# A change to a kernel

A Trainium2 kernel in raw Bass. Each change is traced through the code before it is run; then its result is given, and at the end why.

## The inputs

From the reference program:

~~~python
D_MODEL = 1024
BATCH = 1
SEQ = 256
DEPTH = 2
MEM_LEN = 256
POOL_WIDTH = D_MODEL // 2
POOL_GROUPS = 4
POOL_WINDOWS = (2, 4, 8, 16)
POOL_GROUP_IN = POOL_WIDTH // POOL_GROUPS
POOL_GROUP_OUT = D_MODEL // POOL_GROUPS
CONV_WIDTH = D_MODEL // 2
CONV_KERNEL = 31
IN_COLS = POOL_WIDTH + 2 * CONV_WIDTH + 2 * D_MODEL
N_XHEADS = 4
XHEAD_DIM = D_MODEL // N_XHEADS
D_FF = 2816
N_EXPERTS = 8
TOP_K = 2
N_DENSE = (DEPTH + 1) // 2
N_MOE = DEPTH // 2
EPS = 1e-6
kernel_name = "hybrid_pool_conformer_xattn_moe_trunk"
_drawn_inputs = setup_inputs
def setup_inputs(seed: int = 0) -> dict:
    key = jax.random.key(seed)
    ks = iter(jax.random.split(key, 32))
    f32 = jnp.float32
    def w(shape, fan_in):
        return jax.random.normal(next(ks), shape, f32) * (fan_in ** -0.5)
    def gain(shape):
        return 1.0 + 0.01 * jax.random.normal(next(ks), shape, f32)
    def bias(shape):
        return 0.01 * jax.random.normal(next(ks), shape, f32)
    return {
        "x": jax.random.normal(next(ks), (BATCH, SEQ, D_MODEL), f32),
        "mem": jax.random.normal(next(ks), (BATCH, MEM_LEN, D_MODEL), f32),
        "g_mix": gain((DEPTH, D_MODEL)),
        "w_in": w((DEPTH, D_MODEL, IN_COLS), D_MODEL),
        "w_pool": w((DEPTH, POOL_GROUPS, POOL_GROUP_IN, POOL_GROUP_OUT), POOL_GROUP_IN),
        "pool_scale": 1.0 + 0.02 * jax.random.normal(next(ks), (DEPTH, D_MODEL), f32),
        "w_dw": w((DEPTH, CONV_KERNEL, 1, CONV_WIDTH), CONV_KERNEL),
        "b_dw": bias((DEPTH, CONV_WIDTH)),
        "conv_ln_g": gain((DEPTH, CONV_WIDTH)),
        "conv_ln_b": bias((DEPTH, CONV_WIDTH)),
        "w_conv_out": w((DEPTH, CONV_WIDTH, D_MODEL), CONV_WIDTH),
        "w_mix_out": w((DEPTH, D_MODEL, D_MODEL), D_MODEL),
        "g_xattn": gain((DEPTH, D_MODEL)),
        "g_mem": gain((DEPTH, D_MODEL)),
        "w_xq": w((DEPTH, D_MODEL, D_MODEL), D_MODEL),
        "w_xkv": w((DEPTH, D_MODEL, 2 * D_MODEL), D_MODEL),
        "w_xo": w((DEPTH, D_MODEL, D_MODEL), D_MODEL),
        "g_ffn": gain((DEPTH, D_MODEL)),
        "w_ffn_gu": w((N_DENSE, D_MODEL, 2 * D_FF), D_MODEL),
        "w_ffn_down": w((N_DENSE, D_FF, D_MODEL), D_FF),
        "w_router": w((N_MOE, D_MODEL, N_EXPERTS), D_MODEL),
        "b_router": bias((N_MOE, N_EXPERTS)),
        "w_moe_gu": w((N_MOE, N_EXPERTS, D_MODEL, 2 * D_FF), D_MODEL),
        "w_moe_down": w((N_MOE, N_EXPERTS, D_FF, D_MODEL), D_FF),
        "g_final": gain((D_MODEL,)),
    }
def setup_inputs(seed=0):
    import zlib
    import numpy as np
    out = dict(_drawn_inputs(seed))
    spreads = {}
    factors = {'g_mix': 3.067,
     'conv_ln_g': 6.317,
     'conv_ln_b': 4.026,
     'g_xattn': 8.0,
     'g_mem': 8.0,
     'g_final': 185.002,
     'g_ffn': 8.0,
     'b_router': 64.0}
    for name, (base, spread) in spreads.items():
        noise = np.random.default_rng([zlib.crc32(name.encode()), seed]).standard_normal(out[name].shape)
        drawn = base * np.exp(spread * noise) if base else spread * noise
        out[name] = jnp.asarray(drawn.astype(out[name].dtype))
    for name, factor in factors.items():
        out[name] = (out[name] * factor).astype(out[name].dtype)
    return out
~~~

## The kernel

This version passes the check below. Parts that the changes do not touch are left out, as marked.

~~~python
import math
from contextlib import ExitStack
import concourse.bass as bass
from concourse import mybir
F32 = mybir.dt.float32
F32R = mybir.dt.float32r
I32 = mybir.dt.int32
ALU = mybir.AluOpType
ACT = mybir.ActivationFunctionType
X_AXIS = mybir.AxisListType.X
P = 128
EPS = 1e-6
UNIT = 2048
# ... lines 14 to 27 stand in the diff
        self.of = {}
        self.before = {}
# ... lines 30 to 34 left out
        self.before[label], self.last[bank] = self.last[bank], label
# ... lines 36 to 70 left out
def trunk(nc, x, mem, g_mix, w_in, w_pool, pool_scale, w_dw, b_dw, conv_ln_g, conv_ln_b, w_conv_out,
# ... lines 72 to 74 left out
    S = x.shape[1]
# ... lines 76 to 78 left out
    CC = CW // P
# ... lines 80 to 92 left out
    NA = len(units)
    index = {u: n for n, u in enumerate(units)}
    MW = [1024, 1024, 512, 256]
# ... lines 96 to 103 left out
    NM = len(moe)
# ... lines 105 to 132 left out
        elif kind in ("mix", "xo") and j % 2 == 0:
# ... lines 134 to 208 left out
    with ExitStack() as ctx:
# ... lines 210 to 215 left out
        def share(*users):
            made = []
            for tensors in users:
                with ExitStack() as scope:
                    made += [scope.enter_context(nc.sbuf_tensor(n, s, d)) for n, s, d in tensors]
            names, size = "_".join(t[0] for t in users[0]), max(
                sum(math.prod(s[1:]) for n, s, d in tensors) for tensors in users)
# ... lines 223 to 232 stand in the diff
            nonlocal at
            at += n
            assert at <= RING_M * UNIT
            return arena[:, at - n:at]
# ... lines 237 to 241 left out
        pTl = kTl
# ... lines 243 to 255 left out
        sgc = pu[:, :, PPAD:PPAD + S]
# ... lines 257 to 262 stand in the diff
            [("MH", [P, KC * S], F32R), ("ML", [P, KC * S], F32R)],
            [("hThm", [P, D], F32R), ("hTlm", [P, D], F32R), ("early0", [P, D], F32), ("early1", [P, D], F32)],
            [("xT", [P, KC, S], F32)])
        SH, SL, ysb, sgm, yh, yl, upper_r, ones_r = share(
# ... lines 267 to 270 left out
        hTh, hTl, fin_gain = share([("hTh", [P, 2, S], F32R), ("hTl", [P, 2, S], F32R)],
# ... lines 272 to 348 left out
        hi_ready, lo_ready, unit_used = sem("hi_ready"), sem("lo_ready"), sem("unit_used")
# ... lines 350 to 396 left out
        def upto(turn, each, first):
            return turn * each + first
# ... lines 399 to 434 left out
        for i in range(NM):
# ... lines 436 to 438 left out
        def through(n):
            label = last_result(*units[n])
            return full(label) if label else (unit_used, used_at[n])
        def mthrough(i, turn):
            off, label = i // NM, moe_result(i % NM)
            if label:
# ... lines 445 to 450 stand in the diff
        views = ((pu, 0), (s1, 0), (s2, 1), (s1, 0), (s2, 1))
# ... lines 452 to 550 left out
        def width(n):
            return 1024 if n < NA and units[n][0] == "wpool" else UNIT
        block = ctx.enter_context(nc.Block())
        @block.sync
        def _(sp):
            sp.dma_start(xs[:, 0, :], x[0].rearrange("(t p) d -> p t d", p=P)[:, 0]).then_inc(x_in[0], 16)
            sp.dma_start(rows[0:DEPTH * KC, 0, :], g_mix.rearrange("l (k p) -> (l k) p", p=P)).then_inc(gmix_in, 16)
            sp.dma_start(wdst("a", 0)[:, 0:4], wsrc(*units[0])[:, 0:4]).then_inc(first_half, 16)
            sp.dma_start(wdst("a", 0)[:, 4:8], wsrc(*units[0])[:, 4:8]).then_inc(raw_landed[0], 16)
            sp.dma_start(wdst("b", 1), wsrc(*units[1])).then_inc(raw_landed[1], 16)
            r = DEPTH * KC
            for src in (g_xattn, g_mem, g_ffn, pool_scale, b_dw, conv_ln_g, conv_ln_b):
                v = src.rearrange("l (k p) -> (l k) p", p=P)
                sp.dma_start(rows[r:r + v.shape[0], 0, :], v).then_inc(rows_in, 16)
# ... lines 565 to 567 left out
            sp.dma_start(brow[:, :], b_router).then_inc(rows_in, 16)
            for n, (kind, L, j) in list(enumerate(units))[2:]:
                if n == 3:
                    sp.dma_start(mem_in, mem[0].rearrange("(t p) d -> p t d", p=P)).then_inc(mem_in_s, 16)
                if n >= RING_A:
                    sp.wait_ge(lo_ready, n - RING_A + 1)
                dst, src = wdst(kind, n % RING_A), wsrc(kind, L, j)
                if kind == "gu":
                    for s in range(2):
                        sp.dma_start(dst[:, :, s, :], src[:, :, s, :]).then_inc(raw_landed[n % RING_A], 16)
                else:
                    sp.dma_start(dst, src).then_inc(raw_landed[n % RING_A], 16)
            def load_expert_unit(e, i):
                kind, b, q = moe[i]
                s = i % RING_M
                if kind == "down":
                    w = w_moe_down[0].rearrange("e (b k p) n -> e b p k n", k=2, p=P)
                    src = w[bass.ds(e, 1), F0[b] // 256 + q].rearrange("o p k n -> (o p) k n")
                    sp.dma_start(wdst("down", s), src).then_inc(raw_landed[s], 16)
# ... lines 587 to 589 left out
                if kind == "gu":
                    ks = KC * 128 // fw
                    dst = raw[s].rearrange("p (k s f) -> p k s f", s=2, f=fw)
                    for h in range(2):
                        src = w[bass.ds(e, 1), :, ks * q:ks * q + ks, h, f0:f0 + fw].rearrange("o p k f -> (o p) k f")
                        sp.dma_start(dst[:, :, h, :], src).then_inc(raw_landed[s], 16)
                else:
                    h = 0 if kind == "g" else 1
                    src = w[bass.ds(e, 1), :, 2 * q:2 * q + 2, h, f0:f0 + fw].rearrange("o p k f -> (o p) k f")
                    sp.dma_start(raw[s].rearrange("p (k f) -> p k f", k=2), src).then_inc(raw_landed[s], 16)
            last_dense = {i: max(n for n in range(NA) if n % RING_A == i) for i in range(RING_A)}
            for i in (0, 3, 1, 4, 5, 2, *range(6, RING_M)):
                if i < RING_A:
                    sp.wait_ge(lo_ready, last_dense[i] + 1)
                elif i == RING_A:
                    sp.wait_ge(s_lo, CC * DEPTH)
                    sp.wait_ge(o_lo, 4 * DEPTH)
                load_expert_unit(0, i)
            def load_rows(e, turn, count=P):
                sp.wait_ge(g_lo, upto(turn, 2, 4))
                sp.dma_start(xg[0:count], xblock[bass.ds(e, 1), 0:count].rearrange("o p d -> (o p) d")
                             ).then_inc(xg_in, 16)
            def store_y(e, turn, count=P):
                sp.wait_ge(y_out, upto(turn, 2, 2))
                sp.dma_start(xblock[bass.ds(e, 1), 0:count].rearrange("o p d -> (o p) d"), ysb[0:count, :]
                             ).then_inc(y_stored, 16)
# ... lines 616 to 622 stand in the diff
                    load_rows(1, 0, rows_of(1))
            sp.wait_ge(order_ready, 1)
# ... lines 625 to 631 stand in the diff
                    if i == 22:
                        load_rows(turn + 1, turn, rows_of(turn + 1))
            sp.wait_ge(nit_ready, 1)
            n = sp.value_load(n_it[0:1, 0:1], min_val=NE - 1, max_val=2 * NE - 1)
# ... lines 636 to 649 stand in the diff
            sp.dma_start(fin_gain[:, :, :], g_final.rearrange("(o k p) -> o k p", o=1, p=P).to_broadcast([P, KC, P])
                         ).then_inc(gfin_in, 16)
            for r in range(1, 4):
                m, t = divmod(r, 2)
                sp.wait_ge(out_ready, r)
                sp.dma_start(out[0].rearrange("(t p) d -> p t d", p=P)[:, t, m * 512:m * 512 + 512],
                             xn[:, t, m * 512:m * 512 + 512]).then_inc(stored, 16)
            sp.wait_ge(stored, 4 * 16)
        LANDS = {"gu": 32}
        landed = [0] * RING_M
        dense_landed = []
        for n, (kind, L, j) in enumerate(units):
            landed[n % RING_A] += LANDS.get(kind, 16)
            dense_landed.append(landed[n % RING_A])
# ... lines 664 to 669 left out
        def _(pool):
# ... lines 671 to 838 left out
            pool.wait_ge(y_stored, upto(turn, 16, 16))
            pool.wait_ge(g_lo, upto(turn, 2, 4))
# ... lines 841 to 848 left out
        def _(act):
            a = nc.scalar
            def hi(n):
                if n >= NA:
                    i = n - NA
# ... lines 854 to 863 stand in the diff
                    ms = slice(m * 512, m * 512 + 512)
# ... lines 865 to 868 left out
            def norm_hi(kind, L, pieces=range(4)):
                N = norm_id(kind, L)
                for b in pieces:
                    act.wait_ge(*full(("norm", N, b)))
                    ps = bk(("norm", N, b))[:, :].rearrange("p (c s) -> p c s", c=2)
                    for c in range(2):
                        ins = a.activation(XH[:, 2 * b + c, :], ps[:, c, :], ACT.Copy,
# ... lines 876 to 890 left out
            def v_copies(L, m):
                for t in range(NT):
                    act.wait_ge(*full(("v", L, m, t)))
                    a.activation(v_sb[:, t, m * 512:m * 512 + 512], bk(("v", L, m, t))[:, :],
                                 ACT.Copy).then_inc(v_ready, 1)
# ... lines 896 to 902 left out
            def prob_hi(L, h):
                act.wait_ge(*full(("pT", L, h)))
                a.activation(pTh[:, 2 * h:2 * h + 2, :], bk(("pT", L, h))[:, :].rearrange("p (c s) -> p c s", c=2),
                             ACT.Copy).then_inc(p_hi, 1)
            def out_hi(L, h):
                act.wait_ge(*full(("pv", L, h)))
                a.activation(XH[:, 2 * h:2 * h + 2, :], bk(("pv", L, h))[:, :].rearrange("p (c s) -> p c s", c=2),
                             ACT.Copy).then_inc(o_hi, 1)
            def k_copy(L, j):
                act.wait_ge(*full(("k", L, j)))
                a.activation(kT[:, 2 * j:2 * j + 2, :], bk(("k", L, j))[:, :].rearrange("p (c s) -> p c s", c=2),
                             ACT.Copy).then_inc(kT_ready, 1)
            def copy_hi(out, in_, full_label, s):
                act.wait_ge(*full(full_label))
                a.activation(out, in_, ACT.Copy).then_inc(s, 1)
# ... lines 918 to 924 left out
            a.activation(WH[:, 0, 0:1024], raw[0][:, 0:1024], ACT.Copy).then_inc(hi_half, 1)
# ... lines 926 to 933 left out
            for n, (kind, L, j) in enumerate(units):
# ... lines 935 to 1044 left out
                if kind == "q":
                    act.wait_ge(*full(("q", L, j)))
                    a.activation(qTh[:, 2 * j:2 * j + 2, :],
                                 bk(("q", L, j))[:, :].rearrange("p (c s) -> p c s", c=2),
                                 ACT.Copy).then_inc(q_hi, 1)
# ... lines 1050 to 1065 left out
                if (kind, L, j) == ("xo", 1, 3):
# ... lines 1067 to 1069 left out
                    for t in range(NT):
                        a.activation(xn[:, t, :], xn[:, t, :], ACT.Copy, scale=rs[:, N, t:t + 1]).then_inc(xn_ready, 1)
# ... lines 1072 to 1080 left out
                if (kind, j) == ("gu", 2):
                    act.wait_ge(*full(("hT", L, 0)))
                    a.activation(hTh[:, :, :], bk(("hT", L, 0))[:, :].rearrange("p (c s) -> p c s", c=2),
                                 ACT.Copy).then_inc(hT_hi, 1)
                if kind == "down" and j < NB - 2:
                    act.wait_ge(*full(("hT", L, j + 1)))
                    a.activation(hTh[:, :, :], bk(("hT", L, j + 1))[:, :].rearrange("p (c s) -> p c s", c=2),
                                 ACT.Copy).then_inc(hT_hi, 1)
                if kind == "down" and j == NB - 2:
                    act.wait_ge(*full(("hT", L, j + 1)))
                    for t in range(NT):
                        if t:
                            act.wait_ge(hT_lo, NB)
                            act.wait_ge(*through(n))
                        ts = slice(t * P, t * P + P)
                        a.activation(hTh[:, :, ts],
                                     bk(("hT", L, j + 1))[:, :].rearrange("p (c s) -> p c s", c=2)[:, :, ts],
                                     ACT.Copy).then_inc(hT_hi, 1)
# ... lines 1099 to 1101 left out
            def gather_hi(banks, at_full):
                for b in banks:
                    act.wait_ge(*at_full(b))
                    for c in range(2):
                        ins = a.activation(XH[:, 2 * b + c, 0:P], gathered(b)[:, c, :], ACT.Copy,
                                           scale=gcol("ffn", 1, 2 * b + c))
                    ins.then_inc(g_hi, 1)
            gather_hi(range(4), lambda b: full(("gather", b)))
            act.wait_ge(route, ROUTE_DIFF)
# ... lines 1111 to 1116 stand in the diff
                act.wait_ge(*mfull(("rowsT", b), turn))
                w = HALF if light else P
                a.activation(XH[:, 4 * b:4 * b + 4, 0:w], rows_T(b)[:, :, 0:w], ACT.Copy).then_inc(g_hi, 1)
            def light_scalar(turn, nth):
                def hi_m(i):
# ... lines 1122 to 1129 stand in the diff
                def copy_u(b, h):
                    act.wait_ge(*mfull(("u", b, h), turn))
                    a.activation(early1[:, h * 512:h * 512 + 512], mbk(("u", b, h))[:, :], ACT.Copy).then_inc(half_copied, 1)
                def silu(b, h):
                    act.wait_ge(*folded("g", b, h, nth))
                    act.wait_ge(h_ready, upto(turn, MP, 2 * NB + before_block[b]))
                    w = min(MW[b], 512) // 2
                    a.activation(sgm[:, h * 512:h * 512 + w], mbk(("g", b, h))[:, 0:w], ACT.Silu).then_inc(silu_done, 1)
                def hT_hi_m(b):
                    for h in range(max(1, MW[b] // 512)):
# ... lines 1140 to 1174 stand in the diff
                    a.activation(early1[0:HALF, m * 512:m * 512 + 512], bank[3 + m][HALF:P, :], ACT.Copy
                                 ).then_inc(y_low, 1)
            def turn_scalar(turn, last, next_light=False):
                def hi_m(i):
                    if last and i >= NM:
                        return
# ... lines 1181 to 1188 stand in the diff
                    w = min(MW[b], 512)
                    a.activation(sgm[:, h * 512:h * 512 + w], mbk(("g", b, h))[:, 0:w], ACT.Silu).then_inc(silu_done, 1)
                def hT_hi_m(b):
                    for h in range(max(1, MW[b] // 512)):
                        act.wait_ge(*mfull(("hT", b, h), turn))
                        w = min(MW[b], 512)
# ... lines 1195 to 1202 stand in the diff
                        silu(b, 0)
                        silu(b, 1)
                    if kind == "gu" and q == MW[b] // 128 - 1:
                        silu(b, 0)
                    if (kind, b, q) == ("down", MB - 2, 0):
                        hT_hi_m(MB - 1)
                        if last:
                            act.wait_ge(*mfull(("rowsT", 0), turn))
                            a.activation(PT, bank[ROWS_BANK[0]][:, 0:S].rearrange("p (t s) -> p t s", t=NT),
                                         ACT.Copy).then_inc(PT_ready, 1)
# ... lines 1213 to 1216 left out
                    if (kind, b) == ("down", MB - 1):
                        act.wait_ge(y_stored, upto(turn, 16, 16))
                        for m in range(2):
                            act.wait_ge(*mfull(("y", m), turn))
                            if last:
                                a.activation(yh[:, m, :], bank[3 + m][:, :], ACT.Copy).then_inc(y_hi, 1)
# ... lines 1223 to 1229 stand in the diff
                else:
# ... lines 1231 to 1233 left out
            with act.Fori(LOOP_FROM, n) as it:
                act.wait_ge(tab_ready, it - (LOOP_FROM - 1))
                a.activation(cnts[:, 3:4], cnts[:, 2:3], ACT.Silu).then_inc(tab_ready, 1)
                turn_scalar(it, False)
# ... lines 1238 to 1242 left out
            a.activation(xn[:, 0, ms], xs[:, 0, ms], ACT.Copy, scale=rs[:, norm_id("final", 0), 0:1]
# ... lines 1244 to 1247 left out
        def _(dve):
            v = nc.vector
            dve.wait_ge(c_cnt0, 1 + CC)
# ... lines 1251 to 1266 stand in the diff
                                       ALU.add).then_inc(var_ready, 1)
# ... lines 1268 to 1282 left out
            def mix_lo(L, b):
# ... lines 1284 to 1287 left out
                v.scalar_tensor_tensor(XL[:, 0, :], bk(("norm", N, 0))[:, 0:S], gcol("mix", L, 0),
                                       XH[:, 0, :].bitcast(F32), ALU.mult, ALU.subtract).then_inc(first_lo, 1)
                dve.wait_ge(ht_hi, 4 * N + 1)
                v.scalar_tensor_tensor(XL[:, 1, :], bk(("chunk1", L))[:, 0:S], gcol("mix", L, 1),
                                       XH[:, 1, :].bitcast(F32), ALU.mult, ALU.subtract).then_inc(ht_lo, 1)
# ... lines 1293 to 1315 left out
            def query_lo(L, j):
                dve.wait_ge(q_hi, 4 * L + j + 1)
                b = bk(("q", L, j))[:, :].rearrange("p (c s) -> p c s", c=2)
                v.tensor_tensor((SH, SL)[j // 2][:, 2 * (j % 2):2 * (j % 2) + 2, :], b,
                                qTh[:, 2 * j:2 * j + 2, :].bitcast(F32), ALU.subtract).then_inc(qT_ready, 1)
            def prob_lo(L, h):
                dve.wait_ge(p_hi, 4 * L + h + 1)
                b = bk(("pT", L, h))[:, :].rearrange("p (c s) -> p c s", c=2)
                v.tensor_tensor(pTl[:, 2 * h:2 * h + 2, :], b, pTh[:, 2 * h:2 * h + 2, :].bitcast(F32),
                                ALU.subtract).then_inc(pT_ready, 1)
# ... lines 1326 to 1630 left out
            def gather_lo(banks, want):
                for b in banks:
                    dve.wait_ge(g_hi, want(b))
                    for c in range(2):
                        kk = 2 * b + c
                        ins = v.scalar_tensor_tensor(XL[:, kk, 0:P], gathered(b)[:, c, :], gcol("ffn", 1, kk),
                                                     XH[:, kk, 0:P].bitcast(F32), ALU.mult, ALU.subtract)
                    ins.then_inc(g_lo, 1)
            gather_lo((0, 1), lambda b: b + 1)
            gather_lo((2,), lambda b: b + 1)
# ... lines 1641 to 1646 stand in the diff
            dve.wait_ge(gate_pair, 1)
            v.tensor_tensor(m12[:, 7, :], m12[:, 3, :], m12[:, 6, :], ALU.mult).then_inc(gate_pair, 1)
            def rows_lo(b, turn, light):
                dve.wait_ge(g_hi, upto(turn, 2, 4 + b + 1))
                if light:
                    v.tensor_tensor(XH[:, 4 * b:4 * b + 4, HALF:P], rows_T(b)[:, :, 0:HALF],
                                    XH[:, 4 * b:4 * b + 4, 0:HALF].bitcast(F32), ALU.subtract).then_inc(g_lo, 1)
                else:
                    v.tensor_tensor(XL[:, 4 * b:4 * b + 4, 0:P], rows_T(b),
                                    XH[:, 4 * b:4 * b + 4, 0:P].bitcast(F32),
                                    ALU.subtract).then_inc(g_lo, 1)
# ... lines 1658 to 1665 stand in the diff
                    up = mbk(("g", b, h))[:, w:2 * w] if b == MB - 1 else mbk(("u", b, h))[:, 0:w]
                    dve.wait_ge(silu_done, upto(turn, MP, 2 * NB + piece[b, h] + 1))
                    dve.wait_ge(*folded("u", b, h, nth))
                    v.tensor_tensor(hhm[:, hs], sgm[:, hs], up, ALU.mult).then_inc(h_ready, 1)
                def hT_lo_m(b):
                    for h in range(max(1, MW[b] // 512)):
                        dve.wait_ge(hT_hi, upto(turn, MP, NB + 1 + piece[b, h] + 1))
                        ch = chunk_halves(b, h)
# ... lines 1674 to 1697 stand in the diff
                    ms = slice(m * 512, m * 512 + 512)
                    v.tensor_tensor(ysb[0:HALF, ms], bank[3 + m][0:HALF, :], early1[0:HALF, ms], ALU.add
                                    ).then_inc(y_out, 1)
            def turn_vector(turn, last, next_light=False):
                def lo_m(i):
# ... lines 1703 to 1710 stand in the diff
                        dve.wait_ge(hT_hi, upto(turn, MP, NB + 1 + piece[b, h] + 1))
                        v.tensor_tensor(hTlm[:, hs], mbk(("hT", b, h))[:, 0:min(MW[b], 512)], hThm[:, hs].bitcast(F32),
                                        ALU.subtract).then_inc(hT_lo, 1)
                def gated(b, h, label, up):
                    hs = slice(h * 512, h * 512 + min(MW[b], 512))
                    dve.wait_ge(silu_done, upto(turn, MP, 2 * NB + piece[b, h] + 1))
                    dve.wait_ge(*mfull(label, turn))
                    v.tensor_tensor(hhm[:, hs], sgm[:, hs], up, ALU.mult).then_inc(h_ready, 1)
                def add_early(p):
# ... lines 1720 to 1724 left out
                    if j >= NT:
                        dve.wait_ge(early_add, p - 2 * NT + 1)
# ... lines 1727 to 1734 stand in the diff
                        for h in range(2):
# ... lines 1736 to 1756 left out
                    if last and (kind, b) == ("down", MB - 1):
                        for m in range(2):
# ... lines 1759 to 1765 stand in the diff
                else:
# ... lines 1767 to 1769 left out
            with dve.Fori(LOOP_FROM, n) as it:
                turn_vector(it, False)
# ... lines 1772 to 1794 left out
        def _(pe):
# ... lines 1796 to 1806 left out
            def split(n):
                pe.wait_ge(lo_ready, n + 1)
# ... lines 1809 to 1863 left out
            def feature_major(n, label, right_h, right_l, k_chunks, cols, ready=None):
                wh, wl = split(n)
                wh = wh.rearrange("p (k n) -> p k n", k=k_chunks)
                wl = wl.rearrange("p (k n) -> p k n", k=k_chunks)
# ... lines 1868 to 1880 left out
            def k_part(n, c, chunks):
                wh, wl = split(n)
                wh = wh.rearrange("p (k n) -> p k n", k=KC)
                wl = wl.rearrange("p (k n) -> p k n", k=KC)
# ... lines 1885 to 1891 left out
            def first_unit(n, L):
                wh = WH[:, n % HL, :].rearrange("p (k n) -> p k n", k=KC)
                wl = WL[:, n % HL, :].rearrange("p (k n) -> p k n", k=KC)
# ... lines 1895 to 1904 left out
            def conv_out(n, L, j):
                wh, wl = split(n)
                wh = wh.rearrange("p (k n) -> p k n", k=CC)
                wl = wl.rearrange("p (k n) -> p k n", k=CC)
# ... lines 1909 to 1921 left out
            def q_part(L, j, c, chunks):
                wh, wl = split(index["q", L, j])
                wh = wh.rearrange("p (k n) -> p k n", k=KC)
                wl = wl.rearrange("p (k n) -> p k n", k=KC)
# ... lines 1926 to 1976 left out
            def token_major(n, kind, L, j, left_h, left_l, ready=None, between=None, router=False):
                wh, wl = split(n)
                wh = wh.rearrange("p (k n) -> p k n", k=4)
                wl = wl.rearrange("p (k n) -> p k n", k=4)
# ... lines 1981 to 2035 left out
            for n, (kind, L, j) in enumerate(units):
# ... lines 2037 to 2046 left out
                elif kind == "wpool":
                    pe.wait_ge(pooled_lo, 2 * L + 2)
                    wh, wl = split(n)
# ... lines 2050 to 2118 left out
                elif kind == "gu":
                    b = j // 2
                    wh, wl = split(n)
                    wh = wh.rearrange("p (k n) -> p k n", k=4)
                    wl = wl.rearrange("p (k n) -> p k n", k=4)
# ... lines 2124 to 2139 left out
                elif kind == "down":
# ... lines 2141 to 2150 left out
                    wh, wl = split(n)
                    wh = wh.rearrange("p (k n) -> p k n", k=2)
                    wl = wl.rearrange("p (k n) -> p k n", k=2)
# ... lines 2154 to 2220 left out
            def rows_m(b, turn):
                pe.wait_ge(xg_in, upto(turn, 16, 16))
# ... lines 2223 to 2227 left out
            def light_tensor(turn, nth):
# ... lines 2229 to 2244 left out
                def hT_m(b):
                    for h in range(max(1, MW[b] // 512)):
                        pe.wait_ge(h_ready, upto(turn, MP, 2 * NB + piece[b, h] + 1))
# ... lines 2248 to 2254 left out
                for i, (kind, b, q) in enumerate(moe):
                    if i == 0:
                        pe.wait_ge(g_lo, upto(turn, 2, 3))
                    if i == 2:
                        pe.wait_ge(g_lo, upto(turn, 2, 4))
# ... lines 2260 to 2266 stand in the diff
                                claim_m((kind, b, 0), turn)
                            claim_m((kind, b, 1), turn)
                        for k in range(2):
                            kk = 2 * q + k
                            for h in range(2):
                                o = k * 1024 + h * 512
                                ins = both(mbk((kind, b, h))[:, :], XH[:, kk, 0:P], wh[:, o:o + 512], wl[:, o:o + 512],
# ... lines 2274 to 2278 left out
                    elif kind == "gu":
# ... lines 2280 to 2298 left out
                    else:
                        wh = wh.rearrange("p (k n) -> p k n", k=2)
                        wl = wl.rearrange("p (k n) -> p k n", k=2)
                        opens, final = (b, q) == (0, 0), b == MB - 1
                        for m in range(2):
                            ps = claim_m(("y", m), turn) if opens else bank[3 + m]
                            ms = slice(m * 512, m * 512 + 512)
                            for k in range(2):
                                ks = slice((2 * q + k) * P, (2 * q + k) * P + P)
                                ins = both(ps[:, :], hThm[:, ks], wh[:, k, ms], wl[:, k, ms], opens and k == 0,
# ... lines 2309 to 2315 left out
                    if i in FOLD_G:
# ... lines 2317 to 2323 stand in the diff
                        rows_m(1, turn)
            def turn_tensor(turn, last, first=False):
                def hT_m(b):
                    for h in range(max(1, MW[b] // 512)):
                        pe.wait_ge(h_ready, upto(turn, MP, 2 * NB + piece[b, h] + 1))
# ... lines 2329 to 2333 left out
                for i, (kind, b, q) in enumerate(moe):
# ... lines 2335 to 2339 left out
                    if not first and i == 0:
                        pe.wait_ge(g_lo, upto(turn, 2, 3))
                    if not first and i == 2:
                        pe.wait_ge(g_lo, upto(turn, 2, 4))
# ... lines 2344 to 2350 stand in the diff
                                claim_m((kind, b, 0), turn)
                            claim_m((kind, b, 1), turn)
                        for k in range(2):
                            kk = 2 * q + k
                            for h in range(2):
                                o = k * 1024 + h * 512
                                ins = mm3(mbk((kind, b, h))[:, :], XH[:, kk, 0:P], XL[:, kk, 0:P], wh[:, o:o + 512],
                                          wl[:, o:o + 512], kk == 0, kk == KC - 1)
# ... lines 2359 to 2362 left out
                    elif kind == "gu":
# ... lines 2364 to 2382 left out
                    else:
                        wh = wh.rearrange("p (k n) -> p k n", k=2)
                        wl = wl.rearrange("p (k n) -> p k n", k=2)
# ... lines 2386 to 2450 left out
~~~

## The check

Each version is built for the chip and then run in the instruction-level simulator with its race detector on. The run must end, and the outputs must be finite and agree with the reference within bounds. A version can fail by a data race, a semaphore race, a deadlock, NaN or inf, wrong values, a read of memory that it has not written, or a refusal by the build. The simulator fills memory that was never written with NaN and refuses most reads of bytes that still belong to an earlier tile.

## Change 1, to the kernel above

~~~diff
--- before.py
+++ after.py
@@ -14,14 +14,15 @@
 RING_A = 4
 RING_M = 11
 HL = 3
+AHEAD = 4
 WARM = 7
 EARLY_AT = (13, 14, 17, 18, 21, 22, 25, 26)
 WARM_UP = (11, 7)
 HALF = P // 2
 LIGHT = (1, 3, 5)
 LOOP_FROM = 6
-FOLD_G = {5: (0, 0), 6: (0, 1), 13: (1, 0), 14: (1, 1), 25: (2, 0), 30: (3, 0)}
-FOLD_U = {9: (0, 0), 10: (0, 1), 17: (1, 0), 18: (1, 1), 26: (2, 0)}
+FOLD_G = {4: (0, 0), 5: (0, 1), 12: (1, 0), 13: (1, 1), 24: (2, 0), 30: (3, 0)}
+FOLD_U = {8: (0, 0), 9: (0, 1), 16: (1, 0), 17: (1, 1), 25: (2, 0)}
 class BankPlan:
     def __init__(self):
         self.used = [0] * 8
@@ -223,10 +224,12 @@
             sb("home_" + names, [P, size])
             return made
         QKV = RING_A * UNIT
-        _, qTh, _, kTl, vl, arena = share(
+        _, qTh, _, kTl, vl, arena, arena_r = share(
             [("below", [P, QKV], F32), ("qTh", [P, 8, S], F32R), ("between", [P, 8, S], F32), ("kTl", [P, 8, S], F32R),
              ("vl", [P, NT, D], F32R)],
-            [("arena", [P, RING_M * UNIT], F32)])
+            [("arena", [P, RING_M * UNIT], F32)],
+            [("arena_r", [P, RING_M * UNIT], F32R)])
+        low = [arena_r[:, s * UNIT:(s + 1) * UNIT] for s in range(RING_M)]
         raw = [arena[:, s * UNIT:(s + 1) * UNIT] for s in range(RING_M)]
         at = RING_A * UNIT
         def carve(n):
@@ -257,6 +260,11 @@
         rows = gate_b[:, 0:3 * P].rearrange("p (r n) -> p r n", r=3)
         WH = sb("WH", [P, HL, UNIT], F32R)
         WL = sb("WL", [P, HL, UNIT], F32R)
+        high = [t[:, (NA + j) % HL, :] for t, j in ((WH, 0), (WH, 1), (WL, 0), (WL, 1), (WH, 2), (WL, 2))]
+        def hi_of(i):
+            return high[i % RING_M % 6]
+        def lo_of(i):
+            return low[i % RING_M]
         xs = sb("xs", [P, NT, D])
         xn = sb("xn", [P, NT, D])
         MH, ML, hThm, hTlm, early0, early1, xT = share(
@@ -445,6 +453,10 @@
                 b, k = per.of[label]
                 return bank_full[b], upto(turn, per.used[b], off * per.used[b] + base[b] + k)
             return unit_used, upto(turn, used_per, off * used_per + used_base + moe_used[i % NM])
+        def slot_free(i, turn):
+            if i < 6 and isinstance(turn, int) and turn == 0:
+                return through(NA - 3 + (0, 1, 0, 1, 2, 2)[i])
+            return mthrough(i - (5 if i % RING_M < 5 else RING_M if i % RING_M == 5 else 6), turn)
         xn_b = xn[:, :, :].rearrange("p t d -> p (t d)")
         s1 = xn_b[:, 0:W1].rearrange("p (c s) -> p c s", c=CC)
         s2 = xn_b[:, W1:W1 + W2].rearrange("p (c s) -> p c s", c=CC - 1)
@@ -616,7 +628,7 @@
             def rows_of(turn):
                 return HALF if turn in LIGHT else P
             for i in range(RING_M, NM):
-                sp.wait_ge(lo_ready, NA + i - RING_M + 1)
+                sp.wait_ge(*mthrough(i - RING_M, 0))
                 load_expert_unit(0, i)
                 if i == 22:
                     sp.wait_ge(xrows_out, 2 * NT * 16)
@@ -625,7 +637,7 @@
             for turn in range(1, LOOP_FROM):
                 e = sp.value_load(order[0:1, turn:turn + 1], min_val=1, max_val=NE - 2)
                 for i in range(NM):
-                    sp.wait_ge(lo_ready, upto(turn, NM, NA + i - RING_M + 1))
+                    sp.wait_ge(*mthrough(i - RING_M, turn))
                     load_expert_unit(e, i)
                     if i == 14:
                         store_y(turn - 1, turn, rows_of(turn - 1))
@@ -636,14 +648,14 @@
             with sp.Fori(LOOP_FROM, n) as it:
                 e = sp.value_load(order[0:1, bass.ds(it, 1)], min_val=0, max_val=NE - 1)
                 for i in range(NM):
-                    sp.wait_ge(lo_ready, upto(it, NM, NA + i - RING_M + 1))
+                    sp.wait_ge(*mthrough(i - RING_M, it))
                     load_expert_unit(e, i)
                     if i == 14:
                         store_y(it - 1, it)
                     if i == 22:
                         load_rows(it + 1, it)
             for i in range(NM):
-                sp.wait_ge(lo_ready, upto(n, NM, NA + i - RING_M + 1))
+                sp.wait_ge(*mthrough(i - RING_M, n))
                 load_expert_unit(NE - 1, i)
                 if i == 14:
                     store_y(n - 1, n)
@@ -854,10 +866,13 @@
                     act.wait_ge(raw_landed[i % RING_M], landed_base[i % RING_M] + moe_landed[i])
                 else:
                     act.wait_ge(raw_landed[n % RING_A], dense_landed[n])
-                if n >= HL:
+                if n >= NA:
+                    act.wait_ge(*slot_free(i, 0))
+                elif n >= HL:
                     act.wait_ge(*through(n - HL))
-                s = raw[n % RING_A] if n < NA else raw[(n - NA) % RING_M]
-                a.activation(WH[:, n % HL, 0:width(n)], s[:, 0:width(n)], ACT.Copy).then_inc(hi_ready, 1)
+                s = raw[n % RING_A] if n < NA else raw[i % RING_M]
+                d = WH[:, n % HL, :] if n < NA else hi_of(i)
+                a.activation(d[:, 0:width(n)], s[:, 0:width(n)], ACT.Copy).then_inc(hi_ready, 1)
             def squares(N, src, pieces, ready):
                 for i, (m, t) in enumerate(pieces):
                     act.wait_ge(*ready(i, t))
@@ -1111,6 +1126,7 @@
             a.activation(m12[:, 3, :], m12[:, 2, :], ACT.Exp).then_inc(ex_ready, 1)
             act.wait_ge(zero_ready, 1)
             a.activation(cnts[:, 3:4], cnts[:, 2:3], ACT.Silu).then_inc(tab_ready, 1)
+            hi(NA + 3)
             act.sem_inc(y_out, 2)
             act.sem_inc(y_stored, 16)
             def rows_hi(b, turn, light):
@@ -1122,8 +1138,8 @@
                     s = (i % NM) % RING_M
                     extra = per_slot[s] if i >= NM else 0
                     act.wait_ge(raw_landed[s], upto(turn, per_slot[s], landed_base[s] + extra + moe_landed[i % NM]))
-                    act.wait_ge(*mthrough(i - HL, turn))
-                    a.activation(WH[:, (NA + i) % HL, :], raw[s], ACT.Copy).then_inc(hi_ready, 1)
+                    act.wait_ge(*slot_free(i, turn))
+                    a.activation(hi_of(i), raw[s], ACT.Copy).then_inc(hi_ready, 1)
                 def copy_g(b, h):
                     act.wait_ge(*mfull(("g", b, h), turn))
                     a.activation(early0[:, h * 512:h * 512 + 512], mbk(("g", b, h))[:, :], ACT.Copy).then_inc(half_copied, 1)
@@ -1140,35 +1156,33 @@
                         act.wait_ge(*mfull(("hT", b, h), turn))
                         a.activation(chunk_halves(b, h)[:, :, :, 0:HALF], hT_halves(b, h), ACT.Copy).then_inc(hT_hi, 1)
                 for i in range(NM):
-                    if i:
-                        hi_m(i + 2)
-                    if i in (4, 12):
+                    hi_m(i + AHEAD)
+                    if i in (3, 11):
                         copy_g(i // 8, 0)
                         copy_g(i // 8, 1)
-                    if i in (6, 14):
+                    if i in (4, 12):
                         silu(i // 8, 0)
+                    if i in (5, 13):
+                        silu(i // 8, 1)
                     if i in (7, 15):
-                        silu(i // 8, 1)
-                    if i in (8, 16):
-                        copy_u(i // 8 - 1, 0)
-                        copy_u(i // 8 - 1, 1)
-                    if i in (13, 21):
+                        copy_u(i // 8, 0)
+                        copy_u(i // 8, 1)
+                    if i in (12, 20):
                         hT_hi_m(i // 8 - 1)
-                    if i == 24:
+                    if i == 23:
                         copy_g(2, 0)
                         copy_u(2, 0)
-                    if i == 26:
+                    if i == 24:
                         silu(2, 0)
+                    if i == 28:
+                        hT_hi_m(2)
                     if i == 29:
-                        hT_hi_m(2)
-                    if i == 30:
                         copy_g(3, 0)
                     if i == 31:
                         silu(3, 0)
                         rows_hi(0, turn, False)
                         hT_hi_m(3)
                         rows_hi(1, turn, False)
-                hi_m(NM + 2)
                 act.wait_ge(*folded("u", 2, 0, nth))
                 for m in range(2):
                     act.wait_ge(*mfull(("y", m), turn))
@@ -1181,8 +1195,8 @@
                     s = (i % NM) % RING_M
                     extra = per_slot[s] if i >= NM else 0
                     act.wait_ge(raw_landed[s], upto(turn, per_slot[s], landed_base[s] + extra + moe_landed[i % NM]))
-                    act.wait_ge(*mthrough(i - HL, turn))
-                    a.activation(WH[:, (NA + i) % HL, :], raw[s], ACT.Copy).then_inc(hi_ready, 1)
+                    act.wait_ge(*slot_free(i, turn))
+                    a.activation(hi_of(i), raw[s], ACT.Copy).then_inc(hi_ready, 1)
                 def silu(b, h):
                     act.wait_ge(*mfull(("g", b, h), turn))
                     act.wait_ge(h_ready, upto(turn, MP, 2 * NB + before_block[b]))
@@ -1195,8 +1209,7 @@
                         a.activation(hThm[:, h * 512:h * 512 + w], mbk(("hT", b, h))[:, 0:w],
                                      ACT.Copy).then_inc(hT_hi, 1)
                 for i, (kind, b, q) in enumerate(moe):
-                    if i:
-                        hi_m(i + 2)
+                    hi_m(i + AHEAD)
                     if kind in ("g", "gu") and q == 0 and b >= 1:
                         hT_hi_m(b - 1)
                     if kind == "g" and q == 3:
@@ -1223,7 +1236,6 @@
                             else:
                                 a.activation(ysb[:, m * 512:m * 512 + 512], bank[3 + m][:, :],
                                              ACT.Copy).then_inc(y_out, 1)
-                hi_m(NM + 2)
             for turn in range(LOOP_FROM):
                 if turn in LIGHT:
                     light_scalar(turn, LIGHT.index(turn))
@@ -1251,16 +1263,19 @@
             v.reciprocal(icnt[:, :, :], m16[:, :, :]).then_inc(c_cnt, 1)
             def lo(n):
                 dve.wait_ge(hi_ready, n + 1)
-                s = raw[n % RING_A] if n < NA else raw[(n - NA) % RING_M]
-                w = width(n)
+                if n >= NA:
+                    i = n - NA
+                    v.tensor_tensor(lo_of(i), raw[i % RING_M], hi_of(i).bitcast(F32), ALU.subtract
+                                    ).then_inc(lo_ready, 1)
+                    return
+                s, w = raw[n % RING_A], width(n)
                 v.tensor_tensor(WL[:, n % HL, 0:w], s[:, 0:w], WH[:, n % HL, 0:w].bitcast(F32),
                                 ALU.subtract).then_inc(lo_ready, 1)
             def lo_expert(i, half):
                 if half == 0:
                     dve.wait_ge(hi_ready, NA + i + 1)
                 hs = slice(half * 1024, half * 1024 + 1024)
-                return v.tensor_tensor(WL[:, (NA + i) % HL, hs], raw[i][:, hs],
-                                       WH[:, (NA + i) % HL, hs].bitcast(F32), ALU.subtract)
+                return v.tensor_tensor(lo_of(i)[:, hs], raw[i][:, hs], hi_of(i)[:, hs].bitcast(F32), ALU.subtract)
             def norm_var(N):
                 dve.wait_ge(sq_done, 4 * N + 4)
                 v.scalar_tensor_tensor(vv[:, N, :], ss[:, N, :, 0], EPS, ss[:, N, :, 1], ALU.add,
@@ -1641,6 +1656,7 @@
             lo_expert(1, 1).then_inc(lo_ready, 1)
             gather_lo((3,), lambda b: b + 1)
             lo(NA + 2)
+            lo(NA + 3)
             dve.wait_ge(ex_ready, 1)
             link(v.tensor_scalar(m12[:, 6, :], m12[:, 3, :], 1.0, None, ALU.add))
             v.reciprocal(m12[:, 6, :], m12[:, 6, :]).then_inc(gate_pair, 1)
@@ -1658,8 +1674,8 @@
             def light_vector(turn, nth):
                 def lo_m(i):
                     dve.wait_ge(hi_ready, upto(turn, NM, NA + i + 1))
-                    v.tensor_tensor(WL[:, (NA + i) % HL, :], raw[(i % NM) % RING_M],
-                                    WH[:, (NA + i) % HL, :].bitcast(F32), ALU.subtract).then_inc(lo_ready, 1)
+                    v.tensor_tensor(lo_of(i), raw[i % RING_M], hi_of(i).bitcast(F32), ALU.subtract
+                                    ).then_inc(lo_ready, 1)
                 def gated(b, h):
                     w = min(MW[b], 512) // 2
                     hs = slice(h * 512, h * 512 + w)
@@ -1674,24 +1690,21 @@
                         v.tensor_tensor(ch[:, :, :, HALF:P], hT_halves(b, h), ch[:, :, :, 0:HALF].bitcast(F32),
                                         ALU.subtract).then_inc(hT_lo, 1)
                 for i in range(NM):
-                    if i:
-                        lo_m(i + 2)
-                    if i in (10, 18):
+                    lo_m(i + AHEAD)
+                    if i in (9, 17):
                         gated(i // 8 - 1, 0)
                         gated(i // 8 - 1, 1)
-                    if i in (13, 21):
+                    if i in (12, 20):
                         hT_lo_m(i // 8 - 1)
-                    if i == 27:
+                    if i == 25:
                         gated(2, 0)
                     if i == 28:
                         hT_lo_m(2)
-                    if i == 30:
+                    if i == 31:
                         gated(3, 0)
                         rows_lo(0, turn, False)
                         hT_lo_m(3)
-                    if i == 31:
                         rows_lo(1, turn, False)
-                lo_m(NM + 2)
                 dve.wait_ge(y_stored, upto(turn, 16, 16))
                 for m in range(2):
                     dve.wait_ge(y_low, 2 * nth + m + 1)
@@ -1703,8 +1716,8 @@
                     if last and i >= NM:
                         return
                     dve.wait_ge(hi_ready, upto(turn, NM, NA + i + 1))
-                    v.tensor_tensor(WL[:, (NA + i) % HL, :], raw[(i % NM) % RING_M],
-                                    WH[:, (NA + i) % HL, :].bitcast(F32), ALU.subtract).then_inc(lo_ready, 1)
+                    v.tensor_tensor(lo_of(i), raw[i % RING_M], hi_of(i).bitcast(F32), ALU.subtract
+                                    ).then_inc(lo_ready, 1)
                 def hT_lo_m(b):
                     for h in range(max(1, MW[b] // 512)):
                         hs = slice(h * 512, h * 512 + min(MW[b], 512))
@@ -1727,8 +1740,7 @@
                     v.scalar_tensor_tensor(xs[:, t, ms], early[j][:, ms], early_gate[:, j:j + 1], xs[:, t, ms],
                                            ALU.mult, ALU.add).then_inc(early_add, 1)
                 for i, (kind, b, q) in enumerate(moe):
-                    if i:
-                        lo_m(i + 2)
+                    lo_m(i + AHEAD)
                     if kind in ("g", "gu") and q == 0 and b >= 1:
                         hT_lo_m(b - 1)
                     if kind == "u" and q == 3:
@@ -1759,7 +1771,6 @@
                             dve.wait_ge(y_hi, m + 1)
                             v.tensor_tensor(yl[:, m, :], bank[3 + m][:, :], yh[:, m, :].bitcast(F32),
                                             ALU.subtract).then_inc(y_lo, 1)
-                lo_m(NM + 2)
             for turn in range(LOOP_FROM):
                 if turn in LIGHT:
                     light_vector(turn, LIGHT.index(turn))
@@ -2260,7 +2271,7 @@
                     if kind == "down" and q % 2 == 0:
                         pe.wait_ge(hT_lo, upto(turn, MP, NB + 1 + piece[b, q // 2] + 1))
                     pe.wait_ge(lo_ready, upto(turn, NM, NA + i + 1))
-                    wh, wl = WH[:, (NA + i) % HL, :], WL[:, (NA + i) % HL, :]
+                    wh, wl = hi_of(i), lo_of(i)
                     if kind in ("g", "u"):
                         if q == 0:
                             if b == 0:
@@ -2317,7 +2328,7 @@
                         fold("g", *FOLD_G[i])
                     if i in FOLD_U:
                         fold("u", *FOLD_U[i])
-                    if i in (12, 20, 28):
+                    if i in (11, 19, 27):
                         hT_m(i // 8 - 1)
                     if i == 31:
                         hT_m(3)
@@ -2344,7 +2355,7 @@
                     if kind == "down" and q % 2 == 0:
                         pe.wait_ge(hT_lo, upto(turn, MP, NB + 1 + piece[b, q // 2] + 1))
                     pe.wait_ge(lo_ready, upto(turn, NM, NA + i + 1))
-                    wh, wl = WH[:, (NA + i) % HL, :], WL[:, (NA + i) % HL, :]
+                    wh, wl = hi_of(i), lo_of(i)
                     if kind in ("g", "u"):
                         if q == 0:
                             if b == 0:
~~~

### Trace

1. Diff in order.
 - AHEAD=4. FOLD_G and FOLD_U keys move one unit earlier, except 30.
 - `arena_r`, an F32R alias of the arena; `low[s]` lies on the same bytes as `raw[s]`.
 - `high`: six slots from WH and WL; `hi_of`, `lo_of`, `slot_free`.
 - sync: expert reloads wait `mthrough(i - RING_M, …)` instead of `lo_ready`.
 - scalar: `hi`, `hi_m` write `hi_of(i)` after `slot_free`; `hi(NA + 3)` is added; light steps move; the final `hi_m(NM + 2)` goes.
 - vector: `lo`, `lo_expert`, `lo_m` write `lo_of(i)`; `lo(NA + 3)` is added; light steps move.
 - tensor: operands are `hi_of`, `lo_of`; light `hT_m` runs after 11, 19, 27.

2. Units per expert. Blocks 0 and 1 take 8 g/u units each; block 2 takes 4 `gu` (8*2*512/2048) and block 3 takes 2. Down takes 2816/256 = 11. NM = 16+4+2+11 = 33 = 3*11. So `i % RING_M` is stable over turns and equals `(i % NM) % RING_M`, also for i = 33..36. The fold and copy indices fit this order: b0 0-7, b1 8-15, down b0 16-19, gu b2 20-23, down b1 24-27, gu b3 28-29, down b2 30-31, down b3 32.

3. Does `share` give three users one address? Each user's tensors are entered in a scope that is closed before the next, and the home takes the maximum size. Seven names are unpacked from 5+1+1. There is no growth.

4. Is `high` freed by the right unit? Slot 0..10 maps to high 0,1,2,3,4,5,0,1,2,3,4.
 - i=11: slot 0, waits for 6 (slot 6, high 0).
 - i=15: waits for 10, high 4.
 - i=16: slot 5, waits for 5, high 5.
 - i=17: slot 6, waits for 11, high 0.
 - Turn 1, i=4: waits for -1, which is unit 32 of the turn before, slot 10, high 4. i=5: -6, unit 27, slot 5.
 - i=36: slot 3, waits for 31, slot 9, high 3.
 Every wait names the previous user of the buffer.

5. First use, turn 0, i<6. High 0 and 2 are WH and WL of (NA)%3, last used by dense unit NA-3; 1 and 3 by NA-2; 4 and 5 by NA-1. The tuple (0,1,0,1,2,2) gives exactly these. `through` is the tensor engine's completion, which itself followed the dense `lo` write of WL.

6. In-place low. `v.tensor_tensor(lo_of(i), raw[i % RING_M], hi_of(i)…)` writes the exact bytes it reads; a full overlap at the same offset is not the shifted overlap that is dangerous, and `tensor_tensor` has no 2-port mode, as the Trainium skill's VectorE page says. Does the scalar engine still read raw? `dve.wait_ge(hi_ready, …)` orders that. For `lo_expert`, half 1 follows half 0's wait. Both inputs start at partition 0, and the F32R output is what WL already was.

7. Reload. Raw slot i may be overwritten only after the tensor engine has read low of i-11. The new wait `mthrough(i - RING_M, turn)` says this; that unit waited `lo_ready`, so the scalar and vector reads are behind it too. In turn 1, i=0, it means unit 22 of turn 0. Inside the loop the register form is the one the scalar engine uses.

8. Counts of `hi_ready`. Before: 3 ahead, then 3..35 per turn. Now NA..NA+3, then 4..36, 33 per turn. Both `hi_m` and `lo_m` return for i >= NM when `last`. The value `upto(turn, NM, NA+i+1)` matches.

9. Heavy deadlock? At step i the old `hi_m(i+2)` waited for unit i-1. The new `hi_m(i+4)` waits for i-1, i-2 or i-7. At i=0 it waits for unit 32 of the last turn, which the removed end call waited for one step earlier. The raw of i+4 needs unit i-7 done, so sync is not in a cycle; `store_y` at 14 needs only the previous turn's y. On the scalar engine no tighter wait arises.

10. `lo(NA + 3)` on the vector engine stands before `ex_ready`, and needs `hi(NA + 3)`, which follows `zero_ready` and the Silu on scalar. Can `zero_ready` hang on later vector work? The printed vector lines from there to the turn loop do not increment `zero_ready`, so not directly; the writer of `zero_ready` is left out. This remains a small unknown.

11. Light turn, first block.
 - Scalar 3: `hi_m(7)`, then `copy_g(0,*)` waits for unit 3, whose low was made earlier.
 - Tensor: after unit 4 fold g(0,0), after 5 g(0,1). Scalar 4 and 5: the silus.
 - Scalar 7: `copy_u` after unit 7. Tensor folds after 8 and 9.
 - Vector 9: `lo_m(13)` needs `hi_m(13)`, which needs unit 8; then `gated(0,*)` needs the fold after 9.
 - Tensor after 11: `hT_m(0)`. Scalar 12: `silu(1,0)` needs the fold after unit 12, then `hT_hi_m(0)`. Vector 12: `hT_lo_m(0)`.
 All waits point to units whose weights were prepared at least four steps earlier.

12. Does moving `hT_m(0)` before the claim of u(1) cross the bank plan? In the old heavy turn scalar takes hT(0) at step 8 before `hi_m(11)`, so hT(0) precedes u(1) at 12; the old light turn issued it after 12. A shared bank would have blocked one of these two orders, so the banks differ. The same check covers hT(1) against unit 20 and hT(2) against 28: g(2) first would need its silu before hT(1), hT(1) first would block the old light claim.

13. Light end. Scalar 23: copies of b2; tensor folds after 24, 25; vector 25 gates; `hT_m(2)` after 27; scalar and vector 28. Scalar 29: `hi_m(33)` needs unit 28 and the next expert's load (after unit 22), then `copy_g(3,0)` after unit 29. Fold after 30. Scalar 31: `hi_m(35)` needs unit 30, then silu, rows, hT, in the old order. Vector 31: `lo_m(35)`, `gated(3,0)`, `rows_lo(0)`, `hT_lo(3)`, `rows_lo(1)`, also the old order. i=32: `hi_m(36)` needs 31.

14. Buffer reuse with earlier light steps.
 - `hThm`: hT(1) now overwrites at 20 what down b0 (16-19) reads. `hT_m(1)` is issued after unit 19, matmuls complete in program order by the Trainium skill's TensorE page, and `hi_m(24)` waits for 19 too.
 - `early0`: `copy_g(1)` at 11 follows both silus, which waited for the folds.
 - `early1`: `copy_u(1)` at 15 follows `hT_hi_m(0)`, behind gates that waited for the u folds.
 - `hhm`: `gated(1)` at 17 follows `hT_lo_m(0)` at 12.
 - `sgm`: guarded by the `h_ready` wait in `silu`.
 The orders of folds, copies and silus are unchanged, so counted semaphores keep their meaning.

15. Weighing. Nothing failed. The riskiest access is the in-place low in the DMA ring; `sp.wait_ge(*mthrough(i - RING_M, turn))` closes it. Left-out uses of WH or WL in expert turns, and `zero_ready`, are the remaining risk. The forecast is a pass.

Verdict before the run: it passes the check (chance of passing: 80 in 100).

### Result

The version passed the check. It also gave the right result on a Trainium2 chip.

## Why change 1 passed

A near version failed with a data race:

~~~text
RaceCondition: Single-core race (core 0)
WRITE(WH) without proper synchronization with prior op READ(WH) which is DVE instruction #618, but this WRITE is only synchronized with DVE instructions through #616.
Prior Instruction I-5910 : DVE TensorTensor wait:S[hi_ready]>=107 out=[dt.float32r@WL_set+2048:[[6144, 128], [1, 2048]]] in=[dt.float32@arena_set+4096:[[22528, 128], [1, 2048]], dt.float32@WH_set+2048:[[6144, 128], [1, 2048]]] op=AluOpType.subtract  update:S[lo_ready]++1
[cut]
~~~

From that version to this one:

~~~diff
--- before.py
+++ after.py
@@ -261,5 +261,5 @@
         WH = sb("WH", [P, HL, UNIT], F32R)
         WL = sb("WL", [P, HL, UNIT], F32R)
-        high = [WH[:, 1, :], WH[:, 2, :], WL[:, 1, :], WL[:, 2, :], WH[:, 0, :], WL[:, 0, :]]
+        high = [t[:, (NA + j) % HL, :] for t, j in ((WH, 0), (WH, 1), (WL, 0), (WL, 1), (WH, 2), (WL, 2))]
         def hi_of(i):
             return high[i % RING_M % 6]
~~~

The six `high` buffers lie over the dense ring, so an expert's first writes must wait for the dense unit that last used each one. `slot_free` waits `through(NA - 3 + (0, 1, 0, 1, 2, 2)[i])`, which is right only if buffer 0 is the slot of unit NA-3, buffer 1 that of NA-2, and so on. `t[:, (NA + j) % HL, :]` keeps this, since NA+j and NA-3+j share a slot of `WH` and `WL` (HL=3).

The near version fixed the order instead, starting with `WH[:, 1, :]`. Its message names the read: `hi_ready>=107` is `lo` of n=106, with raw slot 106%4=2 (offset 4096) and WH slot 106%3=1 (offset 2048). The weight shapes give NA=107 (two layers of 37 units plus 33), so 106 is the last dense unit. The unnamed write is likely `hi(NA)`. There buffer 0 was unit 106's slot, while the wait covered only unit 104, so nothing ordered the write after that vector read.

The rule comes from the code and the message: the wait must cover the buffer's last user. In later use, `mthrough(i - (5 if …))` does so by slot. The near version on a chip: not run.

The trace in hindsight. The forecast was right. Step 5 decided it: it matched the tuple (0,1,0,1,2,2) to the buffers' dense users, which is what the near version broke; step 4 closed the later reuse. Step 15 ranked the in-place low as riskiest, but the near run broke at the dense-to-expert handover. The result settles step 10's open doubt about `zero_ready`, whose writer is left out: no hang there. Steps 2 (unit order) and 12 (bank plan) rested on inference from left-out lines; the pass agrees with them.

To carry over. When buffers of an old ring get a new numbering, compute for each new index which old unit last used those bytes, ring phase included, and check that the first write's wait covers that unit.
